# A change to a kernel

A Trainium2 kernel in raw Bass for eight cores. Each change is traced through the code before it is run; then its result is given, and at the end why.

## The inputs

From the reference program:

~~~python
D_MODEL = 1024
BATCH = 1
SEQ = 1024
DEPTH = 1
ATT_HEAD_DIM = 64
ATT_HEADS_PER_GROUP = 8
ATT_GROUPS = ((128, 1), (512, 4), (2048, 16))
ATT_N_HEADS = ATT_HEADS_PER_GROUP * len(ATT_GROUPS)
ATT_WIDTH = ATT_N_HEADS * ATT_HEAD_DIM
ATT_OUT_WIDTH = ATT_HEADS_PER_GROUP * ATT_HEAD_DIM
ATT_BLOCK = 128
ROPE_THETA = 500000.0
ROPE_DIM = ATT_HEAD_DIM // 4
HGRN_EXPAND = 128
HGRN_HEADS = D_MODEL // HGRN_EXPAND
HGRN_KEY_DIM = HGRN_EXPAND
HGRN_VAL_DIM = D_MODEL // HGRN_HEADS
HGRN_WIDTH = HGRN_HEADS * HGRN_KEY_DIM
HGRN_V_WIDTH = HGRN_HEADS * HGRN_VAL_DIM
HGRN_CHUNK = 64
N_BRANCH = 2
MIX_IN_WIDTH = 3 * ATT_WIDTH + 2 * HGRN_WIDTH + 2 * HGRN_V_WIDTH + N_BRANCH * D_MODEL
D_FF = 2816
PLE_DIM = 256
ALPHA = (2 * DEPTH) ** 0.25
BETA = (8 * DEPTH) ** -0.25
LN_EPS = 1e-5
RMS_EPS = 1e-6
kernel_name = "hybrid_dilated_attn_hgrn2_macaron_deepnorm"
_drawn_inputs = setup_inputs
def setup_inputs(seed: int = 0) -> dict:
    key = jax.random.key(seed)
    ks = jax.random.split(key, 24)
    f32 = jnp.float32
    def nrm(k, shape, scale):
        return jax.random.normal(k, shape, f32) * scale
    def gain(k, shape):
        return 1.0 + 0.05 * jax.random.normal(k, shape, f32)
    def bias(k, shape):
        return 0.02 * jax.random.normal(k, shape, f32)
    x = jax.random.normal(ks[0], (BATCH, SEQ, D_MODEL), f32)
    p = jax.random.normal(ks[1], (DEPTH, BATCH, SEQ, PLE_DIM), f32)
    start = jax.random.randint(ks[2], (BATCH, 1), 0, 4096, dtype=jnp.int32)
    positions = start + jnp.arange(SEQ, dtype=jnp.int32)[None, :]
    return {
        "x": x,
        "p": p,
        "positions": positions,
        "ffn1_w_in": nrm(ks[3], (DEPTH, D_MODEL, 2 * D_FF), D_MODEL ** -0.5),
        "ffn1_w_out": nrm(ks[4], (DEPTH, D_FF, D_MODEL), BETA * D_FF ** -0.5),
        "ln1_g": gain(ks[5], (DEPTH, D_MODEL)),
        "ln1_b": bias(ks[6], (DEPTH, D_MODEL)),
        "w_mix_in": nrm(ks[7], (DEPTH, D_MODEL, MIX_IN_WIDTH), D_MODEL ** -0.5),
        "hgrn_lb_logits": nrm(ks[8], (DEPTH + 1, HGRN_WIDTH), 0.5),
        "hgrn_norm_g": gain(ks[9], (DEPTH, HGRN_V_WIDTH)),
        "w_proj_attn": nrm(ks[10], (DEPTH, ATT_OUT_WIDTH, D_MODEL), ATT_OUT_WIDTH ** -0.5),
        "w_proj_hgrn": nrm(ks[11], (DEPTH, HGRN_V_WIDTH, D_MODEL), HGRN_V_WIDTH ** -0.5),
        "w_mix_out": nrm(ks[12], (DEPTH, D_MODEL, D_MODEL), BETA * D_MODEL ** -0.5),
        "ln2_g": gain(ks[13], (DEPTH, D_MODEL)),
        "ln2_b": bias(ks[14], (DEPTH, D_MODEL)),
        "ffn2_w_in": nrm(ks[15], (DEPTH, D_MODEL, 2 * D_FF), D_MODEL ** -0.5),
        "ffn2_w_out": nrm(ks[16], (DEPTH, D_FF, D_MODEL), BETA * D_FF ** -0.5),
        "ln3_g": gain(ks[17], (DEPTH, D_MODEL)),
        "ln3_b": bias(ks[18], (DEPTH, D_MODEL)),
        "ple_w_proj": nrm(ks[19], (DEPTH, PLE_DIM, D_MODEL), BETA * PLE_DIM ** -0.5),
        "ple_w_gate": nrm(ks[20], (DEPTH, D_MODEL, D_MODEL), D_MODEL ** -0.5),
    }
def setup_inputs(seed=0):
    import zlib
    import numpy as np
    out = dict(_drawn_inputs(seed))
    spreads = {}
    factors = {'hgrn_lb_logits': 6.108, 'hgrn_norm_g': 7.347, 'ln2_b': 2.962, 'ln3_b': 3.028}
    for name, (base, spread) in spreads.items():
        noise = np.random.default_rng([zlib.crc32(name.encode()), seed]).standard_normal(out[name].shape)
        drawn = base * np.exp(spread * noise) if base else spread * noise
        out[name] = __import__('jax').numpy.asarray(drawn.astype(out[name].dtype))
    for name, factor in factors.items():
        out[name] = (out[name] * factor).astype(out[name].dtype)
    return out
~~~

## The kernel

This version passes the check below. Parts that the changes do not touch are left out, as marked.

~~~python
import math
import numpy as np
import concourse.bass as bass
from concourse import mybir
from contextlib import ExitStack
F32 = mybir.dt.float32
F32R = mybir.dt.float32r
I32 = mybir.dt.int32
ACT = mybir.ActivationFunctionType
ALU = mybir.AluOpType
CORES = 8
P = 128
SEQ = 1024
OWN = SEQ // CORES
BEFORE = SEQ - OWN
DM = 1024
HALF = 512
KT = DM // P
# ... lines 19 to 25 left out
GROUPS = 3
PAIRS = 4
DH = 64
ATT_HEADS = 2 * PAIRS
ATT_OUT = ATT_HEADS * DH
ROPE_DIM = 16
ROPE_HALF = ROPE_DIM // 2
# ... lines 33 to 36 left out
PLE_DIM = 256
ROPE_COLS = SEQ + ROPE_HALF
F32_BYTES = 4
RAW_SLOTS = 4
# ... lines 41 to 46 left out
FIRST_UNIT = FILL_BASE - OUT_UNITS
RAW_BEFORE = 2 * FT // RAW_SLOTS
MORE_OUT = 6
RAW_RING = RAW_SLOTS + MORE_OUT
# ... lines 51 to 57 left out
class Weights:
    def __init__(self, nc, ctx, dram):
# ... lines 60 to 66 left out
        self.raw_ready = [ctx.enter_context(nc.semaphore(f"w_raw_ready{s}")) for s in range(RAW_SLOTS)]
        self.hi_ready = ctx.enter_context(nc.semaphore("w_hi_ready"))
        self.ready = ctx.enter_context(nc.semaphore("w_ready"))
        self.used = ctx.enter_context(nc.semaphore("w_used"))
    def raw_place(self, u):
        at = u - FIRST_UNIT
        if u >= ATT_BASE:
            s, use = u % RAW_SLOTS, RAW_BEFORE + STEP_USES + (u - ATT_BASE) // RAW_SLOTS
        elif at % RAW_RING < RAW_SLOTS:
            s, use = (FIRST_UNIT + at % RAW_RING) % RAW_SLOTS, RAW_BEFORE + at // RAW_RING
        else:
            s, use = at % RAW_RING - RAW_SLOTS, at // RAW_RING
# ... lines 79 to 83 left out
        place, arrived, _ = self.raw_place(u)
# ... lines 85 to 91 left out
        place, arrived, _ = self.raw_place(FIRST_UNIT + at)
        sp.dma_start(place, self.dram[unit, :, :]).then_inc(arrived, 16)
    def arrived(self, act, u):
        _, arrived, loads = self.raw_place(u)
# ... lines 96 to 119 left out
LN_TILES = ((0, 4), (4, 6), (6, 8))
LN_BANKS = (1, 3) * KT + (1, 3, 0, 2, 4, 5, 1, 3)
class LayerNorm:
    def __init__(self, nc, ctx, K, name, index, y):
        def sb(n, shape, dt=F32):
            return ctx.enter_context(nc.sbuf_tensor(f"{name}_{n}", shape, dt))
        def sem(n):
            return ctx.enter_context(nc.semaphore(f"{name}_ln_{n}"))
        self.K, self.index = K, index
# ... lines 129 to 133 left out
        self.cols = sb("cols", [P, 2, KT])
        self.step = Step(sem("step"))
# ... lines 136 to 138 left out
        self.low_ready = sem("low_even"), sem("low_odd")
    def loads(self, sp):
        sp.dma_start(self.cols[:, :, :], self.K.ln_cols_dram[self.index, :, :, :]).then_inc(self.loaded, 16)
    def statistics(self, dve, t):
# ... lines 143 to 147 left out
        ins.then_inc(self.step.sem, 1)
    def moments(self, dve, group):
        dve.wait_ge(self.step.sem, self.step.count)
# ... lines 151 to 170 left out
    def row_gpsimd(self, pool, t):
        acc = self.K.acc
        pool.wait_ge(self.scale_ready, self.group(t) + 1)
        pool.tensor_scalar(acc[:, t, :], acc[:, t, :], self.rstd[:, t:t + 1], self.shift[:, t:t + 1],
                           ALU.mult, ALU.add).then_inc(self.xn_ready, 1)
    def turn(self, pe, n):
        K, (first, last), k = self.K, LN_TILES[n // KT], n % KT
        if k == 0:
            pe.wait_ge(self.xn_ready, last)
        if LN_BANKS[n] in LN_BANKS[:n]:
            before = max(x for x in range(n) if LN_BANKS[x] == LN_BANKS[n])
            pe.wait_ge(self.y_ready, before + 1)
        for t in range(first, last):
            ins = pe.transpose(K.ps[LN_BANKS[n]][:, (t - first) * P:(t - first + 1) * P], K.acc[:, t, k * P:(k + 1) * P], K.ident[:, :])
        ins.then_inc(self.turned, 1)
    def part(self, n):
        first, last = LN_TILES[n // KT]
        return (slice(None), n % KT, slice(first * P, last * P))
    def width(self, n):
        first, last = LN_TILES[n // KT]
# ... lines 191 to 194 left out
    def wait_gained(self, eng, n):
        if n == 0:
            eng.wait_ge(self.loaded, 16)
        if n >= 4:
            eng.wait_ge(self.low_ready[n % 2], n // 2 - 1)
# ... lines 200 to 207 left out
    def low(self, eng, n):
# ... lines 209 to 211 left out
        eng.tensor_tensor(self.K.hT_lo[self.part(n)], self.y[:, n % 4, self.width(n)], self.K.hT_hi[self.part(n)].bitcast(F32),
                          ALU.subtract).then_inc(self.low_ready[n % 2], 1)
# ... lines 214 to 217 left out
HG_BLOCKS = 2
# ... lines 219 to 227 left out
STEP_USES = len([at for at in range(len(STEPS)) if at % RAW_RING == 0])
# ... lines 229 to 270 left out
def ffn_block(nc, K, name):
    W, ps, hT_hi, hT_lo, ident = K.W, K.ps, K.hT_hi, K.hT_lo, K.ident
    with ExitStack() as ctx:
        def sb(n, shape, dt=F32):
            return ctx.enter_context(nc.sbuf_tensor(f"{name}_{n}", shape, dt))
        def at(n, shape, place, dt=F32):
            return nc.alloc_sbuf_tensor_at(f"{name}_{n}", shape, dt, offset=place)
        def sem(n):
            return ctx.enter_context(nc.semaphore(f"{name}_{n}"))
# ... lines 280 to 345 left out
        sum_made, w_high, w_ready, product_done = sem("sum_made"), sem("w_high"), sem("w_ready"), sem("product_done")
        first_kept, p5_kept, p7_kept, left_silu, right_silu = (sem(n) for n in ("first_kept", "p5_kept", "p7_kept", "left_silu", "right_silu"))
        combined = sem("combined")
        right_step, g_left_made = sem("right_step"), sem("g_left_made")
        right_stored, left_stored = sem("right_stored"), sem("left_stored")
# ... lines 351 to 358 stand in the diff
            return p + 3 if p < EARLY_PAIRS else 3 * p
        def c21_made(p):
            return p + 3 if p < EARLY_PAIRS else 3 * p + 1
        def sums_made(p):
# ... lines 363 to 480 left out
        def _(act):
# ... lines 482 to 598 left out
            for at in range(4, len(STEPS) + EARLY):
# ... lines 600 to 614 left out
                if at in FILL_KEPT:
# ... lines 616 to 619 left out
                    act.activation(rows[:, index * HALF:(index + 1) * HALF], ps[FILL_BANKS[block % 2]][:, :], ACT.Copy).then_inc(fill_free, 1)
        @block.gpsimd
        def _(pool):
            def sums(p):
# ... lines 624 to 628 left out
                pool.tensor_tensor(s1, u[:, left], u[:, right], ALU.add).then_inc(sum_made, 1)
# ... lines 630 to 637 left out
            def right_half(p):
# ... lines 639 to 641 left out
                pool.tensor_tensor(g_right, p5_sum[p % 2], p7_sum, ALU.add).then_inc(right_step, 1)
                pool.wait_ge(right_step, p57_made(p))
                pool.wait_ge(combined, u_made(p))
                pool.tensor_tensor(g_right, g_right, u_sum, ALU.add).then_inc(right_step, 1)
# ... lines 646 to 669 left out
        def _(dve):
# ... lines 671 to 700 left out
            def u_of(p):
# ... lines 702 to 706 left out
                dve.tensor_tensor(u_sum, bank(p, P6), first_sum[p % 2], ALU.add).then_inc(combined, 1)
            def c12(p):
# ... lines 709 to 714 left out
                dve.tensor_tensor(silu_right, bank(p, P3), u_sum, ALU.add).then_inc(combined, 1)
            def c21(p):
                made(dve, p, P4)
                dve.wait_ge(left_stored, 16 * p)
                dve.tensor_tensor(g_left, bank(p, P4), u_sum, ALU.add).then_inc(combined, 1)
# ... lines 720 to 722 left out
            def add_out(q):
                tiles = out_tiles(q, FT - 1)
                for t in tiles:
                    for c in range(2):
# ... lines 727 to 733 left out
                        dve.scalar_tensor_tensor(a, ps[out_bank(q, t, c)][:, :], 0.5, a, ALU.mult, ALU.add).then_inc(out_free, 1)
# ... lines 735 to 806 left out
        def _(pe):
# ... lines 808 to 866 left out
            def fill_step(at, n):
                if n == 0:
                    for low in L.low_ready:
                        pe.wait_ge(low, KT // 2)
                if n % 4 == 0:
                    if n < 8:
                        pe.wait_ge(out_free, 12)
                    else:
                        pe.wait_ge(fill_free, n // 4 - 1)
# ... lines 876 to 887 left out
class RopeTables:
    def __init__(self, nc, ctx, K, positions):
        def sb(n, shape, dt=F32):
            return ctx.enter_context(nc.sbuf_tensor(f"rope_{n}", shape, dt))
        self.K, self.positions, self.angle, self.x = K, positions, K.sin, K.cos
        self.turns = K.gates[:, 0:ROPE_COLS]
        self.cols, self.freq = sb("cols", [P, 2]), sb("freq", [P, ROPE_HALF])
        self.loaded, self.ready = ctx.enter_context(nc.semaphore("rope_loaded")), ctx.enter_context(nc.semaphore("rope_ready"))
        self.setup = Step(ctx.enter_context(nc.semaphore("rope_setup")))
    def loads(self, sp):
        sp.dma_start(self.positions[:, 0:SEQ], self.K.positions_dram.broadcast_to([P, SEQ])).then_inc(self.loaded, 16)
        sp.dma_start(self.positions[:, SEQ:ROPE_COLS], self.K.own_positions_dram).then_inc(self.loaded, 16)
        sp.dma_start(self.cols[:, :], self.K.rope_cols_dram).then_inc(self.loaded, 16)
        sp.dma_start(self.freq[:, :], self.K.rope_freq_dram.broadcast_to([P, ROPE_HALF])).then_inc(self.loaded, 16)
    def vector(self, dve, part):
        angle, turns, x, after = self.angle[:, :], self.turns, self.x[:, :], self.setup.after
# ... lines 904 to 914 left out
        if part == 2:
# ... lines 916 to 919 left out
            dve.tensor_scalar(by_slot, by_slot, self.cols[:, 1:2], None, ALU.mult).then_inc(self.ready, 1)
# ... lines 921 to 935 left out
class Piece:
    def __init__(self, unit, kind, index, first, width, part=None, parts=4):
        self.unit, self.kind, self.index, self.first, self.width, self.part = unit, kind, index, first, width, part
        self.opens = part in (None, 0)
        self.closes = part in (None, parts - 1)
        self.mark = self.bank_use = self.rope = None
def number_pieces(pieces):
    use = rope = 0
    for mark, p in enumerate(pieces):
        p.mark, p.bank_use = mark, use
# ... lines 946 to 952 left out
def spans(width):
    part = width // -(-width // HALF)
    return [(first, part) for first in range(0, width, part)]
def slab_pieces(unit, kind, index, parts=4):
    return [Piece(unit + q, kind, index, 0, OWN, q, parts) for q in range(parts)]
def project(pe, K, p, bank, third=None, tokens=None):
# ... lines 959 to 976 left out
KEY_SLOTS = [2 * OWN, 5 * OWN, SEQ]
PAIR_UNITS = [("k", 2), ("v", 2), ("k", 1), ("v", 1), ("k", 0), ("v", 0)]
# ... lines 979 to 981 left out
ATT_BASE = FILL_BASE + FILL_UNITS
ATT_UNITS = PAIRS * len(PAIR_UNITS) + 4 * (len(BETWEEN) + len(AT_END))
RES = 4
RES_Q = OWN // RES
OWN_KEYS = {0: 0, 1: 2 * P, 2: 3 * P}
SCORES_FULL, SCORES_RES = 4 * P, P + 7 * RES_Q
SCORES = SCORES_FULL + SCORES_RES
# ... lines 989 to 997 left out
def residue_slots(r, first, count):
    start = OWN + (RES - 1 - r) + RES * first
    return slice(start, start + RES * (count - 1) + 1, RES)
def v_tile_slots():
    tiles = {V_OWN[g]: (g, slice(0, OWN)) for g in range(GROUPS)}
    tiles[V_BEFORE] = (0, slice(OWN, 2 * OWN))
# ... lines 1004 to 1008 left out
def attention_schedule():
    pieces, order, turns = [], [], []
    unit = 0
    def next_unit():
        nonlocal unit
        order.append(("unit", unit))
        unit += 1
        return ATT_BASE + unit - 1
    def turn(*what):
        order.append(("turn", len(turns)))
        turns.append(what)
    def turn_probs(head):
        turn("probs", head, 0)
        turn("probs", head, 1)
    def add(piece):
        pieces.append(piece)
# ... lines 1025 to 1038 stand in the diff
                    if i and step == 1:
                        turn_probs(first)
                        order.append(("scores", second))
                    if i and step == 2:
                        order.append(("values", first))
                    if i and step == 3:
                        turn_probs(second)
                    if i and step == 4:
                        order.append(("values", second))
                    if step == 6:
                        turn("v", i, 0)
                        turn("v", i, 1)
                    if step == 8:
                        turn("v", i, 2)
            for kind, index in BETWEEN.get(i, []):
                for n in range(4):
                    add(slab_pieces(next_unit() - n, kind, index)[n])
        else:
            for n in range(4 * len(AT_END)):
                add(slab_pieces(next_unit() - n % 4, *AT_END[n // 4])[n % 4])
                if n == 1:
                    turn("v", i - 1, 3)
                    order.append(("scores", first))
                if n == 4:
                    turn_probs(first)
                    order.append(("scores", second))
                if n == 7:
                    order.append(("values", first))
                if n == 8:
                    turn_probs(second)
                if n == 11:
                    order.append(("values", second))
    return number_pieces(pieces), order, turns
def attention_block(nc, K):
    W, ps, ident = K.W, K.ps, K.ident
    MAIN, SCORE_FULL, SCORE_RES, TURN, OUT = (0, 1, 2), 3, 4, (5, 6), 7
    PIECES, ORDER, TURNS = attention_schedule()
# ... lines 1076 to 1078 left out
    turn_at = {what: t for t, what in enumerate(TURNS)}
    evacuated = {}
    for p in PIECES:
        evacuated[p.kind, p.index] = p.bank_use + 1
    with ExitStack() as ctx:
        def sb(n, shape, dt=F32):
            return ctx.enter_context(nc.sbuf_tensor(f"att_{n}", shape, dt))
        def sem(n):
# ... lines 1087 to 1103 stand in the diff
        z_swapped, rope_part, rope_done = sem("z_swapped"), sem("rope_part"), sem("rope_done")
# ... lines 1105 to 1111 stand in the diff
            for n in range(EARLY + RAW_SLOTS, ATT_UNITS + EARLY + RAW_SLOTS):
                W.load(sp, ATT_BASE, n)
        @block.scalar
        def _(act):
            def evacuate(p):
                if not p.closes:
                    return
                act.wait_ge(main_done, p.mark + 1)
                bank = ps[MAIN[p.bank_use % 3]]
# ... lines 1121 to 1132 left out
                act.activation(out, src, ACT.Copy).then_inc(main_free, 1)
# ... lines 1134 to 1138 left out
            for what, x in ORDER:
# ... lines 1140 to 1143 left out
                elif what == "scores":
                    act.wait_ge(negmax_done, x + 1)
                    s = prob[:, x % 2, :]
                    act.activation(s, s, ACT.Exp, bias=neg_max[:, x:x + 1], scale=ATT_SCALE, accum_out=row_sum[:, x:x + 1])\
                       .then_inc(exp_done, 1)
                elif what == "turn" and TURNS[x][0] == "q":
# ... lines 1150 to 1153 left out
                elif what == "turn" and TURNS[x][0] == "probs":
# ... lines 1155 to 1162 left out
                    else:
                        act.activation(probT[:, head % 2, 4:6, :], bank[:, 0:2 * P].rearrange("p (k q) -> p k q", k=2), ACT.Copy)
                        act.activation(probT[0:PROB_TILES[6], head % 2, 6, :], bank[0:PROB_TILES[6], 2 * P:3 * P], ACT.Copy)\
                           .then_inc(turn_free[x % 2], 1)
# ... lines 1167 to 1172 stand in the diff
                def step(ins):
                    nonlocal steps
                    steps += 1
                    ins.then_inc(q_part, 1)
                for table, out in ((cos, q_cos), (sin, q_sin)):
                    by_token = table[:, SEQ:ROPE_COLS].unsqueeze(1).broadcast_to([P, ATT_HEADS, ROPE_HALF])
                    if g:
                        pool.wait_ge(q_roped, 2 * g)
                    for h in range(2):
                        ins = pool.tensor_tensor(out[:, h, :, :], halves[:, h, :, :], by_token, ALU.mult)
                        step(ins)
                pool.wait_ge(q_part, steps)
                pool.tensor_tensor(halves[:, 0, :, :], q_cos[:, 0, :, :], q_sin[:, 1, :, :], ALU.subtract).then_inc(q_roped, 1)
                pool.tensor_tensor(halves[:, 1, :, :], q_cos[:, 1, :, :], q_sin[:, 0, :, :], ALU.add).then_inc(q_roped, 1)
            for g in range(GROUPS):
                rotate_queries(g)
            for what, p in ORDER:
                if what != "piece" or p.rope is None:
                    continue
# ... lines 1192 to 1200 left out
                pool.tensor_tensor(kT[i % 2][g][:, toks], zp, sp_, ALU.add).then_inc(rope_done, 1)
        @block.vector
        def _(dve):
            def softmax_max(head):
# ... lines 1205 to 1207 left out
                for part, (bank, first, width) in enumerate(((SCORE_FULL, 0, SCORES_FULL), (SCORE_RES, SCORES_FULL, SCORES_RES))):
                    dve.tensor_tensor_reduce(prob[:, head % 2, first:first + width], ps[bank][:, 0:width],
                                             mask[:, first:first + width], 1.0, NEG, ALU.add, ALU.max,
                                             row_max[:, head, part:part + 1]).then_inc(score_free, 1)
                dve.wait_ge(score_free, 2 * head + 2)
                dve.tensor_scalar(neg_max[:, head:head + 1], row_max[:, head, 0:1], row_max[:, head, 1:2], -ATT_SCALE,
# ... lines 1214 to 1220 left out
            for what, x in ORDER:
                if what == "unit":
                    split(x + AHEAD)
                elif what == "piece" and x.rope is not None:
                    n = x.rope
                    dve.wait_ge(main_free, x.bank_use + 1)
# ... lines 1227 to 1231 left out
                elif what == "turn" and TURNS[x][0] == "v":
# ... lines 1233 to 1238 left out
                    for t in range(4):
                        rows = width_of(V_SLOTS[at + t][1])
                        if len(full) == 4:
                            if t:
                                continue
# ... lines 1244 to 1247 left out
                elif what == "values":
                    dve.wait_ge(exp_done, x + 1)
                    dve.reciprocal(inv_sum[:, x:x + 1], row_sum[:, x:x + 1]).then_inc(inv_done, 1)
                    dve.wait_ge(inv_done, x + 1)
                    dve.wait_ge(values_done, x + 1)
                    cols = slice(x * DH, (x + 1) * DH)
                    dve.tensor_scalar(K.att_out[:, cols], ps[OUT][:, cols], inv_sum[:, x:x + 1], None, ALU.mult).then_inc(out_read, 1)
# ... lines 1255 to 1260 stand in the diff
            def scores(head):
                i, rows = head // 2, slice(head % 2 * DH, (head % 2 + 1) * DH)
                q, k = [qT[:, g, i, :] for g in range(GROUPS)], kT[i % 2]
                for g in range(GROUPS):
# ... lines 1265 to 1271 left out
                for g in (1, 2):
                    pe.matmul(full[:, OWN_KEYS[g]:OWN_KEYS[g] + P], q[g][rows, :], k[g][rows, 0:OWN], start=True, stop=True)
# ... lines 1274 to 1279 left out
            def turn(t):
                bank = ps[TURN[t % 2]]
                if t >= 2:
                    pe.wait_ge(turn_free[t % 2], t // 2)
                if TURNS[t][0] == "q":
                    g = TURNS[t][1]
                    pe.wait_ge(q_roped, 2 * g + 2)
                    for i in range(PAIRS):
                        ins = pe.transpose(bank[:, i * P:(i + 1) * P], q_tok[:, g, i * P:(i + 1) * P], ident[:, :])
                elif TURNS[t][0] == "probs":
                    _, head, part = TURNS[t]
                    pe.wait_ge(exp_done, head + 1)
                    for n in range(4 * part, min(4 * part + 4, len(PROB_TILES))):
                        width = PROB_TILES[n]
                        ins = pe.transpose(bank[0:width, n % 4 * P:(n % 4 + 1) * P], prob[:, head % 2, n * P:n * P + width], ident[:, :])
                else:
                    _, i, part = TURNS[t]
                    for n in range(4):
                        g, slots = V_SLOTS[4 * part + n]
                        pe.wait_ge(main_free, evacuated["v", (i, g)])
                        ins = pe.transpose(bank[0:width_of(slots), n * P:(n + 1) * P], vT[g][:, slots], ident[:, :])
                ins.then_inc(turn_done, 1)
            def values(head):
# ... lines 1303 to 1308 left out
                if head:
                    pe.wait_ge(out_read, head)
                cols = slice(head % 2 * DH, (head % 2 + 1) * DH)
                out = ps[OUT][:, head * DH:(head + 1) * DH]
                pT = probT[:, head % 2, :, :]
# ... lines 1314 to 1346 left out
VALUE_BLOCKS, ROUNDS, BLOCK_HEADS, ROUND_TILES = 2, 2, 4, 4
# ... lines 1348 to 1353 left out
def hgrn_schedule():
    pieces, order, turns = [], [], []
    level_at = {FIRST_LEVEL + LEVEL_PIECES * l: l - 1 for l in range(len(LEVELS) + 1)}
    def turn(*what):
        for part in range(2):
            order.append(("turn", len(turns)))
            turns.append((*what, part))
# ... lines 1361 to 1372 left out
    def whole(kind, index, parts, after=None):
# ... lines 1374 to 1404 left out
    def first_states(n):
        order.append(("state", n))
    def last_states(n):
        order.append(("state", BLOCK_HEADS + n))
        if n:
            order.append(("out", BLOCK_HEADS + n - 1))
    def last_out(n):
        if n == 0:
            order.append(("out", HEADS - 1))
    for stage in range(HEADS):
        order.append(("unit", unit))
        for first, width in spans(SEQ):
            p = Piece(HGRN_BASE + unit, "f", stage, first, width)
            pieces.append(p)
            for part in range(3):
                order.append(("third", (p, part)))
# ... lines 1421 to 1427 left out
    for block in range(ATT_BLOCKS):
        whole("att", block, ATT_TILES // 2, None if block else last_out)
    number_pieces(pieces)
    uses = {(p.kind, p.index, p.first): p.bank_use for p in pieces if p.closes}
    for p in pieces:
        p.bank_use = uses[p.kind, p.index, p.first]
    return pieces, order, turns
HGRN_MAIN = (0, 1, 2)
HGRN_BANKS = [HGRN_MAIN[n % 3] for n in range(2 * HEADS)] + [1, 2, 0, 7, 5, 6, 1, 2, 0, 5, 6, 1, 2, 0, 7, 5, 6, 0, 1, 2]
VALUE_USE = [2 * HEADS, 2 * HEADS + 9]
def attention_banks():
    pieces, _, _ = hgrn_schedule()
    return [HGRN_BANKS[p.bank_use] for p in pieces if p.kind == "att" and p.closes]
def hgrn_block(nc, K):
    W, ps, ident = K.W, K.ps, K.ident
# ... lines 1443 to 1448 stand in the diff
        def sb(n, shape, dt=F32):
            return ctx.enter_context(nc.sbuf_tensor(f"hg_{n}", shape, dt))
        def sem(n):
            return ctx.enter_context(nc.semaphore(f"hg_{n}"))
# ... lines 1453 to 1457 left out
        aT_hi, aT_lo = sb("aT_hi", [P, ATT_TILES, OWN], F32R), sb("aT_lo", [P, ATT_TILES, OWN], F32R)
# ... lines 1459 to 1474 left out
        main_done, main_free = sem("main_done"), sem("main_free")
# ... lines 1476 to 1481 left out
        block = K.block
# ... lines 1483 to 1488 left out
        last_gate = next(p for p in PIECES if (p.kind, p.index, p.closes) == ("gate", GATE_BLOCKS + LATE_GATES - 1, True))
        @block.sync
        def _(sp):
# ... lines 1492 to 1495 left out
            sp.dma_start(K.pT[:, :, :], K.pT_dram).then_inc(K.norm_loaded, 16)
            sp.dma_start(K.cols[:, :, :, :], K.ln_cols_dram.rearrange("i p s k -> p i s k")).then_inc(K.norm_loaded, 16)
# ... lines 1498 to 1525 left out
        def _(act):
# ... lines 1527 to 1529 left out
            def evacuate(p):
# ... lines 1531 to 1535 left out
                if p.kind == "f":
                    if p.index:
                        act.wait_ge(f_made, 2 * (p.index - 1) + half + 1)
                    act.activation(sig[:, half, :], src, ACT.Sigmoid).then_inc(main_free, 1)
                elif p.kind == "i":
# ... lines 1541 to 1548 left out
                    if t == 0:
                        heads = slice(BLOCK_HEADS * p.index, BLOCK_HEADS * (p.index + 1))
                        act.activation(V_own[:, heads, :], src.rearrange("p (h v) -> p h v", h=BLOCK_HEADS), ACT.Copy).then_inc(main_free, 1)
                    else:
                        act.activation(V(p.index, t - 1), src, ACT.Copy, scale=tile_valid[:, t - 1:t]).then_inc(main_free, 1)
                elif p.kind == "gate":
                    act.activation(K.gates[:, p.index * HALF:(p.index + 1) * HALF], src, ACT.Sigmoid).then_inc(main_free, 1)
# ... lines 1556 to 1619 left out
        def _(dve):
            count = 0
            def step(ins):
# ... lines 1623 to 1626 left out
            def forget(p):
                h, half = p.index, p.first // HALF
                dve.wait_ge(main_free, p.bank_use + 1)
                args = one_minus_lb[:, h:h + 1], lb[:, h:h + 1], ALU.mult, ALU.add
                if half == 0:
# ... lines 1632 to 1634 left out
                    dve.tensor_scalar(F[:, 0:HALF - OWN], sig[:, 0, OWN:HALF], *args).then_inc(f_made, 1)
                else:
                    dve.tensor_scalar(F[:, HALF - OWN:BEFORE], sig[:, 1, :], *args).then_inc(f_made, 1)
# ... lines 1638 to 1640 left out
                    dve.tensor_tensor_scan(decay[:, 1:BEFORE + 1], F[:, :], zero[:, 0:1].broadcast_to([P, BEFORE]), 1.0,
                                           ALU.mult, ALU.add).then_inc(scanned, 1)
# ... lines 1643 to 1681 left out
            setup.after(dve, dve.tensor_scalar(one_minus_lb[:, :], lb[:, :], -1.0, 1.0, ALU.mult, ALU.add))
            for what, x in ORDER:
                if what == "split":
                    W.split_lo(dve, HGRN_BASE, x)
                elif what == "third" and x[0].kind == "f" and x[1] == 2:
                    forget(x[0])
                    if x[0].index == HEADS - 1 and x[0].first:
                        step(dve.tensor_scalar(keys[:, :], F_own[:, :], -1.0, 1.0, ALU.mult, ALU.add))
                        dve.wait_ge(hg_made, 1)
                        step(dve.tensor_tensor(block_products[2], pairs(1, 0), pairs(1, 1), ALU.mult))
                elif what == "diagonal":
                    for half in range(2):
                        dve.wait_ge(level_done, half + 1)
                        step(dve.tensor_tensor(att[:, 4 * half:4 * half + 4, :], ps[LEVEL[half]][:, :].rearrange("p (c t) -> p c t", c=4),
                                               ident[:, :].unsqueeze(1).broadcast_to([P, 4, P]), ALU.mult))
                    step(dve.tensor_tensor(Q[:, :], Q[:, :], F_own[:, :], ALU.mult))
# ... lines 1698 to 1700 left out
                elif what == "turn" and TURNS[x][0] == "att":
# ... lines 1702 to 1716 left out
        def _(pe):
            def run(p, part=None):
                bank = HGRN_BANKS[p.bank_use]
                if p.opens and part in (None, 0):
# ... lines 1721 to 1726 stand in the diff
                    if bank == STATE and p.index:
                        pe.wait_ge(state_ready, BLOCK_HEADS)
                if p.kind == "i":
                    ins = values(p, ps[bank])
# ... lines 1731 to 1734 left out
            def values(p, bank):
                s, toks = ring_slot(p.unit), slice(p.first, p.first + OWN)
                m_hi, m_lo = (w[:, s, :].rearrange("p (h x n) -> p x h n", h=BLOCK_HEADS, x=2) for w in (W.hi, W.lo))
                pairs = [(K.hT_hi[:, 2 * p.part + x, toks], K.hT_lo[:, 2 * p.part + x, toks], m_hi[:, x, :, :], m_lo[:, x, :, :]) for x in range(2)]
                return product(pe, bank[:, :].rearrange("p (h n) -> p h n", h=BLOCK_HEADS), pairs, start=p.opens, stop=p.closes)
            def turn(t):
                what, h, part = TURNS[t]
                bank = ps[TURN[t % 2]]
# ... lines 1743 to 1748 stand in the diff
                    src, tiles = q_tok, range(4 * part, 4 * part + 4)
                else:
                    pe.wait_ge(k_made, h + 1)
                    src, tiles = k_dec, range(4 * part, min(4 * part + 4, TILES_BEFORE))
                for n in tiles:
                    ins = pe.transpose(bank[:, n % 4 * P:(n % 4 + 1) * P], src[:, n * P:(n + 1) * P], ident[:, :])
                ins.then_inc(turn_done, 1)
            for what, x in ORDER:
# ... lines 1757 to 1762 left out
                elif what == "turn":
                    turn(x)
# ... lines 1765 to 1781 left out
                elif what == "state":
# ... lines 1783 to 1785 left out
                    block, cols = x // BLOCK_HEADS, slice(x % BLOCK_HEADS * P, (x % BLOCK_HEADS + 1) * P)
                    pe.wait_ge(main_free, VALUE_USE[block] + TT)
# ... lines 1788 to 1801 left out
            pe.wait_ge(main_free, VALUE_USE[1] + TT)
# ... lines 1803 to 1818 left out
UNITS = TAIL_BASE + TAIL_UNITS
# ... lines 1820 to 1849 left out
def tail_block(nc, K, out):
# ... lines 1851 to 1857 left out
    with ExitStack() as ctx:
        def sb(n, shape, dt=F32):
            return ctx.enter_context(nc.sbuf_tensor(f"tail_{n}", shape, dt))
        def sem(n):
            return ctx.enter_context(nc.semaphore(f"tail_{n}"))
# ... lines 1863 to 1867 left out
        cols, pT = K.cols, K.pT
# ... lines 1869 to 1887 left out
        block = K.block
# ... lines 1889 to 1948 left out
        def _(act):
# ... lines 1950 to 1979 left out
            act.activation(pT_hi[:, :, :], pT[:, :, :], ACT.Copy).then_inc(pT_high, 1)
# ... lines 1981 to 2021 left out
        def _(pool):
# ... lines 2023 to 2025 left out
            pool.tensor_tensor(pT_lo[:, :, :], pT[:, :, :], pT_hi[:, :, :].bitcast(F32), ALU.subtract).then_inc(pT_ready, 1)
# ... lines 2027 to 2031 left out
        def _(dve):
# ... lines 2033 to 2075 left out
            for h in range(2):
# ... lines 2077 to 2079 left out
                dve.tensor_tensor(m[:, half(h)], m[:, half(h)], weighed[:, half(h)], ALU.add).then_inc(merged, 1)
# ... lines 2081 to 2109 left out
            for h in range(2):
# ... lines 2111 to 2113 left out
                dve.tensor_tensor(m[:, half(h)], gate[:, half(h)], ps[FINAL[h]][:, :], ALU.add).then_inc(final, 1)
        @block.tensor
        def _(pe):
# ... lines 2117 to 2146 left out
            def turn(bank, src, first, tiles, done):
                for n in range(tiles):
                    ins = pe.transpose(ps[bank][:, n * P:(n + 1) * P], src[:, (first + n) * P:(first + n + 1) * P], ident[:, :])
                ins.then_inc(done, 1)
# ... lines 2151 to 2220 left out
def decoder_layer(nc, drams, out):
    with ExitStack() as ctx:
        K = Core()
        K.ps = [ctx.enter_context(nc.psum_tensor(f"bank{b}", [P, HALF], F32)) for b in range(8)]
        def sb(n, shape, dt=F32):
            return ctx.enter_context(nc.sbuf_tensor(n, shape, dt))
        K.ident = sb("ident", [P, P])
        K.own_place = nc.sbuf_base
        K.own_h, K.att_out, K.hgrn_out, K.gates = sb("own_h", [P, DM]), sb("att_out", [P, ATT_OUT]), sb("hgrn_out", [P, DM]), sb("gates", [P, 2 * DM])
        assert nc.sbuf_base == K.own_place + (4 * DM + ATT_OUT) * F32_BYTES
        K.const_ready = ctx.enter_context(nc.semaphore("const_ready"))
        K.ident_dram, K.xT_dram, K.x_dram, K.pT_dram = drams["ident"], drams["xT"], drams["x"], drams["pT"]
        K.ln_cols_dram = drams["ln_cols"]
        K.positions_dram, K.own_positions_dram = drams["positions"], drams["own_positions"]
        K.rope_cols_dram, K.rope_freq_dram, K.att_mask_dram = drams["rope_cols"], drams["rope_freq"], drams["att_mask"]
        K.level_masks_dram, K.tile_valid_dram = drams["level_masks"], drams["tile_valid"]
        K.lb_logits_dram, K.norm_g_dram = drams["lb_logits"], drams["norm_g"]
        K.norm_g, K.norm_loaded = sb("norm_g", [P, HEADS]), ctx.enter_context(nc.semaphore("norm_loaded"))
        K.tail_hi_ready, K.tail_lo_ready, K.tail_lo_gpsimd = (ctx.enter_context(nc.semaphore(f"tail_{n}")) for n in ("hi_ready", "lo_ready", "lo_gpsimd"))
        K.hgrn_turned = ctx.enter_context(nc.semaphore("hgrn_turned"))
        K.ring_ready = [ctx.enter_context(nc.semaphore(f"ring_ready{s}")) for s in range(RING)]
        K.W = Weights(nc, ctx, drams["units"])
        K.acc_place = nc.sbuf_base
        K.acc = sb("acc", [P, TT, DM])
        K.g_rows = nc.dram_tensor("g_rows", [FT, P, SEQ], F32).ap()
        K.hg = K.hgrn_out
        h_place = nc.sbuf_base
        with nc.sbuf_tensor("hT_hi", [P, KT, SEQ], F32R) as K.hT_hi, nc.sbuf_tensor("hT_lo", [P, KT, SEQ], F32R) as K.hT_lo:
# ... lines 2249 to 2261 stand in the diff
    q, k = np.arange(P)[:, None], np.arange(P)[None, :]
    half = ROPE_DIM // 2
    freq = np.exp(np.float32(-math.log(ROPE_THETA)) * np.arange(half, dtype=np.float32) * np.float32(2.0 / ROPE_DIM))
    rope = np.zeros((P, 2), np.float32)
# ... lines 2266 to 2270 left out
    for m in LEVELS:
        t = np.concatenate([np.arange(b + m, b + 2 * m) for b in range(0, P, 2 * m)])[None, :]
        level.append((q // (2 * m) == t // (2 * m)) & (q % (2 * m) < m))
# ... lines 2274 to 2279 left out
def core_masks(core):
    start = core * OWN
    row = np.arange(P)
    r, q = row // RES_Q, row // RES_Q + RES * (row % RES_Q)
    seen = np.zeros((P, SCORES), bool)
# ... lines 2285 to 2290 left out
    before = (RES - 1 - r)[:, None] + RES * np.arange(SCORES_RES - P)[None, :]
# ... lines 2292 to 2297 left out
def kernel(**inputs):
# ... lines 2299 to 2303 left out
    def columns(w, first, n=P):
# ... lines 2305 to 2308 left out
    units = _np.empty((UNITS, P, DM), _np.float32)
# ... lines 2310 to 2312 left out
        units[at] = unit
# ... lines 2314 to 2316 left out
    gates = 3 * att + 4 * hgrn
    w_in, w_out = given["ffn1_w_in"][0], given["ffn1_w_out"][0]
    for step in [*range(FFN_STEPS), FFN_STEPS - 1]:
# ... lines 2320 to 2327 left out
    first = {"hg": 3 * att + 3 * hgrn, "q": 0, "gate": gates, "hq": 3 * att}
    def put_blocks(blocks):
        for kind, block in blocks:
# ... lines 2331 to 2333 left out
        for kind, group in PAIR_UNITS:
# ... lines 2335 to 2344 left out
    for block in range(ATT_BLOCKS):
# ... lines 2346 to 2350 left out
    for what, *index in tail_schedule():
        if what == "in":
            step, x = index
# ... lines 2354 to 2395 left out
~~~

## The check

Each version is built for the chip and then run in the instruction-level simulator with its race detector on. The run must end, and the outputs must be finite and agree with the reference within bounds. A version can fail by a data race, a semaphore race, a deadlock, NaN or inf, wrong values, a read of memory that it has not written, or a refusal by the build. The simulator fills memory that was never written with NaN and refuses most reads of bytes that still belong to an earlier tile.

## Change 1, to the kernel above

~~~diff
--- before.py
+++ after.py
@@ -351,8 +351,9 @@
         g_in = [sem(f"g_in{s}") for s in range(G_SLOTS)]
         acc_ready, res_ready, out_free, fill_free = (sem(n) for n in ("acc_ready", "res_ready", "out_free", "fill_free"))
         L = LayerNorm(nc, ctx, K, name, 0, y)
+        K.fill_free, K.low_ready = fill_free, L.low_ready
         side = RopeTables(nc, ctx, K, positions)
-        block = ctx.enter_context(nc.Block())
+        block = K.block
         def u_made(p):
             return p + 1 if p < EARLY_PAIRS else 3 * p - 1
         def c12_made(p):
@@ -1025,14 +1026,23 @@
         order.append(("piece", piece))
     for i in range(PAIRS + 1):
         first, second = 2 * i - 2, 2 * i - 1
+        if i == 0:
+            units, halves = [], spans(KEY_SLOTS[2])
+            for step, (x, n) in enumerate(((0, 0), (1, 0), (0, 1), (1, 1))):
+                if n == 0:
+                    units.append(next_unit())
+                kind, g = PAIR_UNITS[x]
+                add(Piece(units[x], kind, (i, g), *halves[n]))
+                if step:
+                    turn("q", step - 1)
         if i < PAIRS:
             for x, (kind, g) in enumerate(PAIR_UNITS):
+                if i == 0 and x < 2:
+                    continue
                 u = next_unit()
                 for n, (at, width) in enumerate(spans(KEY_SLOTS[g])):
                     add(Piece(u, kind, (i, g), at, width))
                     step = 2 * x + n
-                    if i == 0 and 1 <= step <= GROUPS:
-                        turn("q", step - 1)
                     if i and step == 0:
                         turn("v", i - 1, 3)
                         order.append(("scores", first))
@@ -1087,17 +1097,18 @@
             return ctx.enter_context(nc.semaphore(f"att_{n}"))
         cos, sin = K.cos, K.sin
         q_tok = K.gates[:, 0:GROUPS * ATT_OUT].rearrange("p (g c) -> p g c", g=GROUPS)
+        kT1 = [sb(f"kT1_{g}", [P, KEY_SLOTS[g]]) for g in range(GROUPS)]
+        q_cos, q_sin = sb("q_cos", [P, 2, ATT_HEADS, ROPE_HALF]), sb("q_sin", [P, 2, ATT_HEADS, ROPE_HALF])
+        row_max, neg_max = sb("row_max", [P, ATT_HEADS, 2]), sb("neg_max", [P, ATT_HEADS])
+        row_sum, inv_sum = sb("row_sum", [P, ATT_HEADS]), sb("inv_sum", [P, ATT_HEADS])
+        mask = sb("mask", [P, SCORES])
         qT = sb("qT", [P, GROUPS, PAIRS, OWN])
-        q_cos, q_sin = sb("q_cos", [P, 2, ATT_HEADS, ROPE_HALF]), sb("q_sin", [P, 2, ATT_HEADS, ROPE_HALF])
-        kT = [[sb(f"kT{s}_{g}", [P, KEY_SLOTS[g]]) for g in range(GROUPS)] for s in range(2)]
+        kT = [[sb(f"kT0_{g}", [P, KEY_SLOTS[g]]) for g in range(GROUPS)], kT1]
         vT = [K.acc[:, 2, 0:KEY_SLOTS[0]], K.acc[:, 2, KEY_SLOTS[0]:KEY_SLOTS[0] + KEY_SLOTS[1]], K.acc[:, 3, :]]
         V = K.acc[:, 0:2, :].rearrange("p s (t c) -> p (s t) c", c=P)
-        mask = sb("mask", [P, SCORES])
         z, swapped = sb("z", [P, 2, HALF]), sb("swapped", [P, 2, HALF])
         prob = K.acc[:, 4:6, 0:SCORES]
         probT = K.acc[:, 6:8, 0:len(PROB_TILES) * P].rearrange("p s (t q) -> p s t q", q=P)
-        row_max, neg_max = sb("row_max", [P, ATT_HEADS, 2]), sb("neg_max", [P, ATT_HEADS])
-        row_sum, inv_sum = sb("row_sum", [P, ATT_HEADS]), sb("inv_sum", [P, ATT_HEADS])
         mask_ready = sem("mask_ready")
         main_done, main_free = sem("main_done"), sem("main_free")
         q_part, q_roped = sem("q_part"), sem("q_roped")
@@ -1105,7 +1116,8 @@
         score_done, score_free, negmax_done, exp_done = sem("score_done"), sem("score_free"), sem("negmax_done"), sem("exp_done")
         turn_done, turn_free = sem("turn_done"), [sem(f"turn_free{b}") for b in range(2)]
         values_done, inv_done, out_read = sem("values_done"), sem("inv_done"), sem("out_read")
-        block = ctx.enter_context(nc.Block())
+        K.att_out_read, K.att_main_free = out_read, main_free
+        block = K.block
         @block.sync
         def _(sp):
             sp.dma_start(mask[:, :], K.att_mask_dram).then_inc(mask_ready, 16)
@@ -1167,6 +1179,7 @@
         @block.gpsimd
         def _(pool):
             def rotate_queries(g):
+                pool.wait_ge(K.fill_free, HG_BLOCKS + g + 1)
                 heads = q_tok[:, g, :].rearrange("p (h d) -> p h d", d=DH)[:, :, 0:ROPE_DIM]
                 halves = heads.rearrange("p h (two f) -> p two h f", two=2)
                 steps = 4 * g
@@ -1255,6 +1268,9 @@
         @block.tensor
         def _(pe):
             def piece(p):
+                if p.kind == "k" and p.index == (0, 2) and p.first:
+                    for low in K.low_ready:
+                        pe.wait_ge(low, len(LN_TILES) * KT // 2)
                 if p.opens and p.bank_use >= 3:
                     pe.wait_ge(main_free, p.bank_use - 2)
                 project(pe, K, p, ps[MAIN[p.bank_use % 3]]).then_inc(main_done, 1)
@@ -1443,6 +1459,7 @@
     LEVEL, TURN, STATE = (3, 4), (5, 6), 7
     OUT = LEVEL
     PIECES, ORDER, TURNS = hgrn_schedule()
+    ATT_USES = [p.bank_use for p in attention_schedule()[0] if p.closes]
     DONE = last_marks(PIECES)
     turn_at = {what: t for t, what in enumerate(TURNS)}
     with ExitStack() as ctx:
@@ -1721,6 +1738,8 @@
                     before = [n for n in range(p.bank_use) if HGRN_BANKS[n] == bank]
                     if before:
                         pe.wait_ge(main_free, before[-1] + 1)
+                    elif bank in HGRN_MAIN:
+                        pe.wait_ge(K.att_main_free, max(use for use in ATT_USES if use % 3 == HGRN_MAIN.index(bank)) + 1)
                     elif bank in TURN:
                         b = TURN.index(bank)
                         pe.wait_ge(turn_free[b], len([t for t in range(len(TURNS)) if t % 2 == b]))
@@ -1743,6 +1762,7 @@
                 if t >= 2:
                     pe.wait_ge(turn_free[t % 2], t // 2)
                 if what == "att":
+                    pe.wait_ge(K.att_out_read, ATT_HEADS)
                     src, tiles = K.att_out, range(ATT_TILES)
                 elif what == "q":
                     pe.wait_ge(q_made, part + 1)
@@ -2249,13 +2269,13 @@
             assert nc.sbuf_base == h_place + 2 * KT * SEQ * F32_BYTES
             K.h_place = h_place
             K.arena_place = nc.sbuf_base
+            K.block = ctx.enter_context(nc.Block())
             with nc.sbuf_tensor("cos", [P, ROPE_COLS], F32) as K.cos, nc.sbuf_tensor("sin", [P, ROPE_COLS], F32) as K.sin:
                 ffn_block(nc, K, "ffn1")
                 attention_block(nc, K)
             K.more_raw = [nc.alloc_sbuf_tensor_at(f"more_raw{n}", [P, SLOTS, DM], F32, offset=h_place + (SLOTS + n * KT) * SEQ * F32_BYTES)
                           for n in range(2)]
-            with nc.sbuf_tensor("pT", [P, PLE_DIM // P, OWN], F32) as K.pT, nc.sbuf_tensor("cols", [P, 3, 2, KT], F32) as K.cols, \
-                    nc.Block() as K.block:
+            with nc.sbuf_tensor("pT", [P, PLE_DIM // P, OWN], F32) as K.pT, nc.sbuf_tensor("cols", [P, 3, 2, KT], F32) as K.cols:
                 hgrn_block(nc, K)
                 tail_block(nc, K, out)
 def constants():
~~~

### Trace

1. The diff, hunk by hunk.
 - ffn: `K.fill_free`, `K.low_ready` are exported; `block = K.block` replaces a Block of its own.
 - Attention schedule: the first two units (k and v of group 2) run half 0, half 0, half 1, half 1, with the q turns after pieces 1, 2 and 3.
 - Attention allocation: `kT1`, `q_cos`, `q_sin`, the row statistics and `mask` move ahead of `qT`, `kT0`, `z`, `swapped`.
 - Attention: `out_read` and `main_free` are exported; `K.block` is used.
 - GpSimd: `pool.wait_ge(K.fill_free, HG_BLOCKS + g + 1)`.
 - PE: two waits on `K.low_ready` before the second half of k(0,2).
 - hgrn: `ATT_USES`; a wait on `K.att_main_free` for first uses of banks 0, 1, 2; a wait on `K.att_out_read` in the `att` turn.
 - `decoder_layer`: one Block from ffn to tail.

2. What leaves with the removed Blocks? The boundary between ffn and attention, and that between attention and hgrn. Every SBUF reuse, PSUM reuse and read of an earlier result across them now needs an order of its own. The Trainium skill's architecture page says that each engine has its own instruction stream and synchronizes only through semaphores.

3. Schedule by hand, i = 0. `spans(1024)` gives (0,512) and (512,512). Order: unit 0, k half 0 (mark 0); unit 1, v half 0 (mark 1), turn q0; k half 1 (mark 2), q1; v half 1 (mark 3), q2. The bank uses are 0, 1, 2, 3, so the banks are 0, 1, 2, 0. The fourth waits for `main_free >= 1`. The loop then skips x < 2, and its first remaining step is 4. The turns at steps 6 and 8 stay. `step` was 1, 2, 3 for q0, q1, q2 before, and is again, so no q turn is lost.

4. Can a weight slot be split over while unit 0 is still open? Unit 0 now closes at mark 2. A split held until mark 2 needs pieces 0 to 2, whose bank uses are below 3 and wait for no `main_free`, and turn q0 ahead of piece 2. No cycle arises if the splits that units 0 and 1 need came earlier; `AHEAD` and `last_marks` are left out.

5. Do the key projections read finished `hT`? `LN_TILES` has 3 groups of 8 turns, so n runs 0 to 23 and each parity of `low_ready` ends at 12. The fill waits for 4 per parity, which is n = 0 to 7, tiles 0 to 3, tokens 0 to 511. Pieces 0 and 1 read exactly those. Piece 2 has `p.first` = 512 and waits for `len(LN_TILES) * KT // 2` = 12 per parity. `low` reads `hT_hi`, so the high part is finished too. Closed for tokens 512 to 1023 as well.

6. Are the q rows in `K.gates` finished before rotation? Each fill block ends with `fill_free` + 1. With two hg blocks in front, q block g is number 2 + g, finished at 3 + g: 3, 4, 5. The wait asks for `HG_BLOCKS + g + 1`, the same numbers. The PE turn then waits for `q_roped >= 2 * g + 2`. The rope's scratch in `K.gates` precedes the fill copies inside ffn. Closed.

7. Are `cos` and `sin` finished? GpSimd has `fill_free` from ScalarE, and rotates keys behind DVE's wait for `main_free`, also from ScalarE. ScalarE's queue is strict FIFO by the skill's PSUM page. Which engine last writes the tables is left out, so this rests on unseen lines.

8. PSUM at the first boundary. Layer-norm turns 18 and 22 lie in banks 0 and 1, turn 21 in bank 5. Are their readers finished when pieces 0 and 1 and q0 write? Piece 0 has no wait for `y_ready`. PE already holds the fill's waits: for five blocks, n = 16 gives `fill_free >= 3`; q0 adds `q_roped >= 2`, itself behind `fill_free >= 3`. If the bank readers precede those copies on ScalarE, this closes; the lines of the gain and the step order are left out. Bank 2 comes behind the low wait of 12, which closes turn 19. Bank 6 at q1 has `fill_free >= 4` through GpSimd; whether that covers the last fill block depends on `FILL_BANKS`, also left out. Open, not shown broken.

9. `K.acc`: v half 0 goes to `acc[:, 3, :]` by ScalarE after `main_done`. PE issued the layer-norm transposes earlier, and matmuls complete in program order, so those reads are over. Closed.

10. SBUF reuse at the first boundary: `mask` loads at the head of attention's SP code without a new wait. Its place now lies past 7680 bytes of `kT1` and the small tensors, in early arena space. What ffn held there, and SP's preceding waits, are left out.

11. Second boundary, PSUM. Banks 0, 1, 2 each wait for the last attention use of that residue plus 1: `max(use ...) + 1` against a count that grows one per use. Correct. Banks 3 and 4: DVE read the scores before `neg_max`, ScalarE's exp followed, and PE's probs turn waited for `exp_done >= head + 1`, up to 8. Closed. Bank 7 and `K.att_out`: the `att` turn waits for `out_read >= 8`, eight heads, one increment each. Banks 5 and 6 end with the probs of head 7, consumed by `values(7)`, whose own waits are left out.

12. SBUF at the second boundary: `K.pT` lands on the start of `cos`. SP reaches it after loads up to `ATT_UNITS + EARLY + RAW_SLOTS`, which need raw slots freed by splits late in attention, behind the last key rotation on GpSimd. Consistent, though the exact wait is left out.

13. Semaphores: the exported handles outlive their inner `ExitStack`. hgrn and tail already follow each other inside one Block with separate stacks, so later semaphores there already need values not left over from freed ones. Whether the builder reuses numbers is unknown; no fault follows from printed lines.

14. Weighing: the counts 12, 3/4/5, 8 and the bank maxima are all right, and no printed line shows an unordered pair. The riskiest access is the first projection into banks 0 and 1 behind the layer norm's readers, where the printed lines show the fill's `fill_free` wait, if ScalarE's order serves; a data race there is the main alternative. The forecast is a pass, with modest confidence.

Verdict before the run: it passes the check (chance of passing: 56 in 100).

### Result

The version passed the check. It also gave the right result on a Trainium2 chip.

## Why change 1 passed

A near version failed with a data race:

~~~text
RaceCondition: Single-core race (core 0)
READ(gates) without proper synchronization with prior op WRITE(gates) which is Activation instruction #465, but this READ is only synchronized with Activation instructions through #462.
Prior Instruction I-1880 : ACT Activation wait:S[w_used]>=82 out=[dt.float32@gates_set:[[2048, 128], [1, 512]]] in=[dt.float32@bank6_set:[[512, 128], [1, 512]], 0, 1, 0] func=ActivationFunctionType.Copy  update:S[ffn1_fill_free]++1
[cut]
~~~

From that version to this one (the hunks that bear on the fault; 7 others are left out):

~~~diff
--- before.py
+++ after.py
@@ -352,4 +352,5 @@
         acc_ready, res_ready, out_free, fill_free = (sem(n) for n in ("acc_ready", "res_ready", "out_free", "fill_free"))
         L = LayerNorm(nc, ctx, K, name, 0, y)
+        K.fill_free, K.low_ready = fill_free, L.low_ready
         side = RopeTables(nc, ctx, K, positions)
         block = K.block
@@ -1168,4 +1180,5 @@
         def _(pool):
             def rotate_queries(g):
+                pool.wait_ge(K.fill_free, HG_BLOCKS + g + 1)
                 heads = q_tok[:, g, :].rearrange("p (h d) -> p h d", d=DH)[:, :, 0:ROPE_DIM]
                 halves = heads.rearrange("p h (two f) -> p two h f", two=2)
~~~

Before the change, the end of the ffn's own Block lay between the ScalarE copies into `gates` and the q rotation. With one Block, `q_tok`, a view of `K.gates`, needs an order of its own. `rotate_queries` now opens with `pool.wait_ge(K.fill_free, HG_BLOCKS + g + 1)`, and the copy of each block into `rows` ends with `.then_inc(fill_free, 1)`. With `HG_BLOCKS = 2` the waits are 3, 4 and 5, one per q block if the hg blocks come first. PE's q turns follow through `q_roped`.

The near version shares `K.block` but lacks this wait and the line that exports `K.fill_free`. Its message names the writer, Activation #465, a copy from bank 6 into 512 columns of `gates` that raises `ffn1_fill_free`. The READ was synchronized only through #462. The cut message does not name the reader. The printed order points to the Pool rotation: PE's turn of a q block waits for `q_roped`, which Pool raises only after its own reads of that block. The other waits that change 1 adds (on `K.low_ready`, `K.att_main_free`, `K.att_out_read`) guard different buffers and banks; the near run stopped at this race, so it shows nothing about them.

The message is an instance of the rule on the Trainium skill's architecture page: engines have separate instruction streams and meet only through semaphores.

The trace in hindsight. The forecast was right. Step 6 decided it: 3, 4, 5 recount correctly against `HG_BLOCKS + g + 1`. Step 14 ranks banks 0 and 1 riskiest, whereas the near run broke on `gates`, which step 6 had closed.

Steps 4, 6 (the order of the fill blocks and of the rope's scratch), 7, 8, 10, 11 (banks 5 to 7) and 12 lean on left-out lines, and step 5 on the unseen body of `project`. Step 13 leaves the reuse of semaphore numbers to the builder. The pass settles for the simulator the doubts of step 8 on banks 0, 1, 5 and 6, of step 10 on `mask` and of step 12 on `K.pT`; the right result on the chip is one run's evidence.

To carry over. When separate Blocks are merged into one, list each buffer that one stage writes and the next reads on another engine, and check that the reader waits, directly or through other engines, for a count which the last needed write or a later compute instruction of its engine raises.
